# A change to a kernel

A Trainium2 kernel in Tile for eight cores. Each change is traced through the code before it is run; then its result is given, and at the end why.

## The inputs

From the reference program:

~~~python
D_MODEL = 1024
BATCH = 1
SEQ = 1024
DEPTH = 1
N_ATTN_HEADS = 8
HEAD_DIM = 64
ATTN_WIDTH = N_ATTN_HEADS * HEAD_DIM
N_CONV_GROUPS = 8
CONV_GROUP_DIM = 64
CONV_WIDTH = N_CONV_GROUPS * CONV_GROUP_DIM
CONV_KSIZE = 3
D_FF = 2816
Q_BLOCK = 128
N_SUBLAYERS = 3
N_MOD = 3
EPS = 1e-6
FFN_RES_WEIGHT = 0.5
MIX_IN_WIDTH = 3 * CONV_WIDTH + 3 * ATTN_WIDTH + 2 * D_MODEL
kernel_name = "hybrid_shortconv_stickbreaking_macaron_block"
_drawn_inputs = setup_float32
def setup_float32(seed: int = 0) -> dict:
    key = jax.random.key(0)
    ks = jax.random.split(key, 24)
    f32 = jnp.float32
    L, D = DEPTH, D_MODEL
    def nrm(k, shape, s):
        return jax.random.normal(k, shape, f32) * s
    return {
        "x": nrm(ks[0], (BATCH, SEQ, D), 1.0),
        "c": nrm(ks[1], (BATCH, D), 1.0),
        "w_ada": nrm(ks[2], (L, D, N_SUBLAYERS * N_MOD * D), 0.5 * D ** -0.5),
        "b_ada": nrm(ks[3], (L, N_SUBLAYERS * N_MOD * D), 0.02),
        "norm1_g": 1.0 + nrm(ks[4], (L, D), 0.02),
        "ffn1_w_gu": nrm(ks[5], (L, D, 2 * D_FF), D ** -0.5),
        "ffn1_w_down": nrm(ks[6], (L, D_FF, D), D_FF ** -0.5),
        "norm2_g": 1.0 + nrm(ks[7], (L, D), 0.02),
        "w_mix_in": nrm(ks[8], (L, D, MIX_IN_WIDTH), D ** -0.5),
        "b_merge": nrm(ks[9], (L, 2, D), 0.02),
        "conv_w": nrm(ks[10], (L, CONV_KSIZE, CONV_WIDTH), CONV_KSIZE ** -0.5),
        "w_conv_out": nrm(ks[11], (L, CONV_WIDTH, D), CONV_WIDTH ** -0.5),
        "w_attn_out": nrm(ks[12], (L, ATTN_WIDTH, D), ATTN_WIDTH ** -0.5),
        "w_out": nrm(ks[13], (L, D, D), D ** -0.5),
        "norm3_g": 1.0 + nrm(ks[14], (L, D), 0.02),
        "ffn2_w_gu": nrm(ks[15], (L, D, 2 * D_FF), D ** -0.5),
        "ffn2_w_down": nrm(ks[16], (L, D_FF, D), D_FF ** -0.5),
        "final_g": 1.0 + nrm(ks[17], (D,), 0.02),
    }
def setup_float32(seed=0):
    import zlib
    import numpy as np
    out = dict(_drawn_inputs(seed))
    spreads = {}
    factors = {'norm1_g': 8.0,
     'norm2_g': 7.217,
     'b_merge': 8.0,
     'norm3_g': 64.0,
     'final_g': 8.093,
     'w_attn_out': 3.04}
    for name, (base, spread) in spreads.items():
        noise = np.random.default_rng([zlib.crc32(name.encode()), seed]).standard_normal(out[name].shape)
        drawn = base * np.exp(spread * noise) if base else spread * noise
        out[name] = __import__('jax').numpy.asarray(drawn.astype(out[name].dtype))
    for name, factor in factors.items():
        out[name] = (out[name] * factor).astype(out[name].dtype)
    return out
def setup_inputs():
    return {k: jnp.asarray(v).astype(jnp.bfloat16) for k, v in setup_float32(0).items()}
~~~

## The kernel

This version passes the check below. Parts that the changes do not touch are left out, as marked.

~~~python
# ... lines 1 to 3 stand in the diff
BF = mybir.dt.bfloat16
F32 = mybir.dt.float32
ALU = mybir.AluOpType
AF = mybir.ActivationFunctionType
AX = mybir.AxisListType
GROUPS = [list(range(8))]
ALL = ("core_a", "core_b", "hbm")
P = 128
H = 64
EPS = 1e-6
HS = 2816 // 8
HT = ((0, 128), (128, 128), (256, 96))
NEG = -1.0e30
# ... lines 17 to 24 left out
def kernel(tc, ins, outs):
# ... lines 26 to 28 left out
    pidg = nc.gpsimd.partition_id()
    paced = []
    def load(out, in_, depth=0, eng=None, after=None):
        i = (eng or nc.sync).dma_start(out=out, in_=in_)
        prev = [after] if after is not None else []
        if depth:
            if len(paced) >= depth:
                prev.append(paced[-depth])
            paced.append(i)
        for p in prev:
            tc.add_manual_dep(i.ins, p.ins.name,
# ... lines 40 to 42 left out
    with (
        tc.sbuf_pool(name="wp", bufs=1) as wp,
        tc.sbuf_pool(name="ap", bufs=1) as ap,
        tc.sbuf_pool(name="sp", bufs=3) as sp,
        tc.psum_pool(name="pb", bufs=4) as pb,
        tc.psum_pool(name="pa", bufs=2) as pa,
        tc.manual_schedule(engines={mybir.EngineType.PE, mybir.EngineType.Activation, mybir.EngineType.DVE,
                                    mybir.EngineType.SP}),
    ):
        def b1(name, shape=None, dt=F32):
            return pb.tile(shape or [P, 512], dt, name=name, tag="b1")
        def b2(name):
            return pa.tile([P, 1024], F32, name=name, tag="b2")
        xr = ap.tile([P, 1024], BF, name="xr", tag="t0")
        for c in range(2):
            load(xr[:, c * 512:(c + 1) * 512], ins["x"][0, :, c * 512:(c + 1) * 512])
        craw = ap.tile([P, 1], BF, name="craw")
        load(craw[:], ins["c"][0, :].rearrange("(p o) -> p o", o=1))
        wada = wp.tile([P, 9216], BF, name="wada", tag="Wg")
        load(wada[:, 0:2048], ins["w_ada"][0, :, 0:2048])
        vec = ap.tile([P, P], BF, name="vec")
        load(vec[0:72, :], ins["b_ada"][0, :].rearrange("(j p) -> j p", p=P))
        for i, nm in enumerate(("norm1_g", "norm2_g", "norm3_g")):
            load(vec[72 + 8 * i:80 + 8 * i, :], ins[nm][0, :].rearrange("(j p) -> j p", p=P))
        load(vec[96:112, :], ins["b_merge"][0, :, :].rearrange("t (j p) -> (t j) p", p=P), eng=nc.gpsimd)
        load(vec[112:124, :], ins["conv_w"][0, :, :].rearrange("t (j p) -> (t j) p", p=P), eng=nc.gpsimd)
        fgr = ap.tile([8, P], BF, name="fgr")
        load(fgr[:], ins["final_g"][:].rearrange("(j p) -> j p", p=P), eng=nc.gpsimd)
        def load_gu(nm, tag, depth=0):
            w = wp.tile([P, 8, 2, HS], BF, name=nm + "_s", tag=tag)
            src = ins[nm][0, :, :].rearrange("(k p) (g n) -> p k g n", p=P, g=2)
            for k in range(8):
                load(w[:, k, :, :], src[:, k, :, bass.ds(pid * HS, HS)], depth)
            return w
        def load_dn(nm, tag, depth=0):
            w = wp.tile([P, 3, 1024], BF, name=nm + "_s", tag=tag)
            src = ins[nm][0, :, :]
# ... lines 80 to 83 left out
        D = 3
        wgu1 = load_gu("ffn1_w_gu", "wgu1")
        wd1 = load_dn("ffn1_w_down", "wd1", D)
        for i in range(2048, 9216, 1024):
            load(wada[:, i:i + 1024], ins["w_ada"][0, :, i:i + 1024], D)
        ident = ap.tile([P, P], BF, name="ident")
        nc.gpsimd.memset(ident[:], 0.0)
        nc.gpsimd.affine_select(out=ident[:], in_=ident[:], pattern=[[-1, P]], compare_op=ALU.not_equal,
                                fill=1.0, base=0, channel_multiplier=1)
        nhalf = ap.tile([P, 1], F32, name="nhalf")
        nc.vector.memset(nhalf[:], -0.5)
        epst = ap.tile([P, 1], F32, name="epst")
        nc.vector.memset(epst[:], EPS)
# ... lines 97 to 106 left out
        hmask = ap.tile([P, 1], F32, name="hmask")
        nc.vector.tensor_copy(hmask[:], hsel[:, bass.ds(pidv % 2, 1)])
        halo = ap.tile([P, 9, 8], F32, name="halo")
        nc.vector.memset(halo[:, 0, :], 0.0)
        tri = ap.tile([P, P], BF, name="tri")
        nc.gpsimd.affine_select(out=tri[:], in_=neg1[:], pattern=[[-1, P]], compare_op=ALU.is_gt,
                                fill=0.0, base=0, channel_multiplier=1)
        maskn = ap.tile([P, P], BF, name="maskn")
        nc.gpsimd.affine_select(out=maskn[:], in_=zer[:], pattern=[[1, P]], compare_op=ALU.is_gt,
                                fill=NEG, base=0, channel_multiplier=-1)
        scr = ap.tile([P, 1], F32, name="scr")
        def warm(n):
            ps = b1("warm")
            for i in range(n):
                nc.tensor.matmul(ps[:].rearrange("p (a b) -> p a b", a=4), lhsT=zer[:],
# ... lines 122 to 133 stand in the diff
            with tc.collective(replica_groups=GROUPS, shared_outs=[every[:]], sems=1, stream="ada" + tag) as cc:
                (recv,) = cc.sems
                inc = cc.remote_dma_broadcast_einops(every[:], mine[:], remote_sem=recv, repeat="R p f -> S p R f")
                cc.wait_inc(recv, inc, acquire=[every[:]])
            return lo, hi, every
        def ada_sum(lo, hi, every):
            red = ap.tile([P, hi - lo], F32, name="red%d" % lo)
            nc.vector.tensor_reduce(red[:], every[:].rearrange("p r f -> p f r"), AX.X, ALU.add)
            nc.vector.tensor_tensor(mod[:, lo:hi], red[:], vecT[:, lo:hi], ALU.add)
        def gscale(i):
            gs = ap.tile([P, 8], F32, name="gs%d" % i)
            nc.vector.scalar_tensor_tensor(gs[:], in0=mod[:, 24 * i + 8:24 * i + 16], scalar=1.0,
                                           in1=vecT[:, 72 + 8 * i:80 + 8 * i], op0=ALU.add, op1=ALU.mult)
            return gs
        def gate_half(i):
# ... lines 149 to 154 stand in the diff
        nc.vector.tensor_tensor_reduce(junk[:, 0:512], xr[:, 0:512], xr[:, 0:512], 1.0, 0.0, ALU.mult, ALU.add, ssq[:, 0:1])
        ms = ap.tile([P, 1], F32, name="ms")
        nc.vector.tensor_tensor(ms[:], ssq[:, 0:1], ssq[:, 1:2], ALU.add)
        nc.vector.tensor_scalar(ms[:], ms[:], 1.0 / 1024, EPS, ALU.mult, ALU.add)
        inv1 = ap.tile([P, 1], F32, name="inv1")
        nc.gpsimd.tensor_tensor(inv1[:], ms[:], nhalf[:], ALU.pow)
        warm(9)
        cact = ap.tile([P, 1], F32, name="cact")
        nc.scalar.activation(cact[:], craw[:], AF.Silu)
# ... lines 164 to 174 stand in the diff
        for c in range(2):
            pst = b1("pst", [P, 512], BF)
            for d in range(4):
                nc.tensor.transpose(pst[:, d * P:(d + 1) * P], xn[:, (4 * c + d) * P:(4 * c + d + 1) * P], ident[:])
            (nc.vector.tensor_copy, nc.scalar.copy)[c](xnf[:, c * 512:(c + 1) * 512], pst[:])
        xT = ap.tile([P, 8, P], BF, name="xT")
        pst2 = b1("pst2", [P, 1024], BF)
        for d in range(8):
            nc.tensor.transpose(pst2[:, d * P:(d + 1) * P], xr[:, d * P:(d + 1) * P], ident[:])
        nc.scalar.copy(xT[:].rearrange("p a b -> p (a b)"), pst2[:])
        psf = b1("psf", [P, 8], BF)
        nc.tensor.transpose(psf[:], fgr[:], ident[0:8, 0:8])
        ada_sum(*ada_a)
# ... lines 188 to 190 left out
        warm(4)
        def gather(src, dst, n, chunks, name):
            m = 8 // chunks
            with tc.collective(replica_groups=GROUPS, shared_outs=[dst[:, n, :, :, :]], sems=chunks, stream=name) as cc:
                incs = []
                for i in range(chunks):
                    s = slice(i * m, (i + 1) * m)
                    incs.append(cc.remote_dma_broadcast_einops(
                        dst[:, n, s, :, :], src[:, s, n * H:(n + 1) * H], remote_sem=cc.sems[i],
                        repeat="R p k f -> S p k R f"))
                for i in range(chunks):
                    cc.wait_inc(cc.sems[i], incs[i], acquire=[dst[:, n, i * m:(i + 1) * m, :, :]])
        xna = ap.tile([P, 2, 8, 8, H], BF, name="xna", tag="A2")
        for n in range(2):
            gather(xnT, xna, n, 4, "xg%d" % n)
        def mod1(n, k):
            v = xna[:, n, k, :, :].rearrange("p r f -> p (r f)")
            nc.vector.tensor_scalar(v, v, gs1[:, k:k + 1], mod[:, k:k + 1], ALU.mult, ALU.add)
        def table(func, after):
            nc.scalar.activation(scr[0:after.shape[0], :], after, func, scale=0.0, bias=epst[0:after.shape[0], :])
        def rows(n):
# ... lines 212 to 218 stand in the diff
                for k in range(8):
                    nc.tensor.matmul(ps[0:hn, :], lhsT=wgu[:, k, g, h0:h0 + hn],
# ... lines 221 to 237 stand in the diff
                    ready(k)
                for t in range(2):
                    for g in range(2):
                        nc.tensor.matmul(ps[t][g][:], lhsT=wgu[:, k, g, t * P:(t + 1) * P],
                                         rhs=u[:, 0, k, :, :].rearrange("p r f -> p (r f)"), start=k == 0, stop=k == 7)
# ... lines 243 to 255 stand in the diff
                incs = []
                pds = {}
                def mm(d, ts):
                    if d not in pds:
                        pds[d] = b1("pd")
                    for t in ts:
# ... lines 262 to 271 stand in the diff
                    copies.append(nc.scalar.copy(pf, pd[:]))
                    incs.append(cc.remote_dma_broadcast_einops(
                        recv[:, n, d, :, :], part[:], remote_sem=cc.sems[d], rearrange="R p S f -> S p R f"))
                    if d in hooks:
                        hooks[d]()
                for d in range(8):
                    cc.wait_inc(cc.sems[d], incs[d], acquire=[recv[:, n, d, :, :]])
            return copies
        def residual(n, recv, h, hprev, gh, sq, ds):
            def add(d, ysum):
                nc.vector.scalar_tensor_tensor(h[:, d, rows(n)], in0=ysum[:], scalar=gh[:, d:d + 1],
                                               in1=hprev[:, d, rows(n)], op0=ALU.mult, op1=ALU.add)
                if d % 2:
                    nc.scalar.activation(sq[:, d - 1:d + 1, :], h[:, d - 1:d + 1, rows(n)], AF.Square)
            last = None
            for d in ds:
                ysum = sp.tile([P, H], F32, name="ysum", tag="ysum", bufs=3)
                nc.vector.tensor_reduce(ysum[:], recv[:, n, d, :, :].rearrange("p r f -> p f r"), AX.X, ALU.add)
                if last is not None:
                    add(*last)
                last = (d, ysum)
            add(*last)
        def residual_pe(n, recv, h, hprev, gh, sq, d0):
            ys = b1("ys", [P, 2, H])
            for d in range(2):
                for i in range(8):
                    nc.tensor.matmul(ys[:, d, :], lhsT=ident[:], rhs=recv[:, n, d0 + d, i, :], start=i == 0, stop=i == 7)
            def rest():
                for d in range(2):
                    nc.vector.scalar_tensor_tensor(h[:, d0 + d, rows(n)], in0=ys[:, d, :], scalar=gh[:, d0 + d:d0 + d + 1],
                                                   in1=hprev[:, d0 + d, rows(n)], op0=ALU.mult, op1=ALU.add)
                nc.scalar.activation(sq[:, d0:d0 + 2, :], h[:, d0:d0 + 2, rows(n)], AF.Square)
            return rest
        def new_sq():
            return sp.tile([P, 8, H], BF, name="sq", tag="sq", bufs=2)
        def scaled(h, gs, rs):
            f = rs.stop - rs.start
            t = sp.tile([P, 8, f], F32, name="hn", tag="w2", bufs=2)
            nc.vector.tensor_tensor(t[:], h[:, :, rs], cols(gs[:], 8, f), ALU.mult)
            return t
        def inverse_rms(sq, inv, rs, after=None):
            f = rs.stop - rs.start
            pss = b2("pss")
            for d in range(8):
                nc.tensor.matmul(pss[:, 0:f], lhsT=ones[:], rhs=sq[:, d, :], start=d == 0, stop=d == 7)
            rt = sp.tile([P, H], F32, name="rt", tag="rt", bufs=2)
            nc.scalar.activation(rt[:, 0:f], pss[:, 0:f], AF.Sqrt, scale=1.0 / 1024, bias=epst[:])
            if after is not None:
                table(after, rt[:, 0:1])
# ... lines 321 to 329 stand in the diff
        hT1 = ap.tile([P, 3, 2, 512], BF, name="hT1", tag="hT")
        recv1 = ap.tile([P, 2, 8, 8, H], BF, name="recv1", tag="A4")
# ... lines 332 to 339 stand in the diff
        sq = new_sq()
        residual(0, recv1, h1, xT, gh1, sq, range(0, 4))
        gate_up(xna, wgu1, hT1, 1, 0)
        residual(0, recv1, h1, xT, gh1, sq, range(4, 8))
        gate_up(xna, wgu1, hT1, 1, 1)
        hs = scaled(h1, gs2, rows(0))
        gate_up(xna, wgu1, hT1, 1, 2)
        inverse_rms(sq, inv2, rows(0))
        modulated(0, hs, inv2, 1, u2)
        copies = down(hT1, wd1, recv1, 1, "d11")
        wmi = ins["w_mix_in"][0, :, :].rearrange("(k p) n -> p k n", p=P)
# ... lines 351 to 359 left out
        wgt = wp.tile([P, 8, 2048], BF, name="wgt", tag="Wg")
        for g in range(2):
            for k in range(8):
                load(wgt[:, k, g * 1024:(g + 1) * 1024], wmi[:, k, 3072 + g * 1024:4096 + g * 1024], D,
                     after=copies[7] if (g, k) == (0, 3) else None)
        def column(ps, w, c0, c, n, bias=None):
            if bias is not None:
                nc.tensor.matmul(ps[:, c, :], lhsT=vec[0:124, :],
                                 rhs=ident[0:124, bias + c:bias + c + 1].broadcast_to([124, H]), start=True, stop=False)
            for k in range(8):
                nc.tensor.matmul(ps[:, c, :], lhsT=w[:, k, c0 + c * P:c0 + (c + 1) * P],
# ... lines 371 to 387 stand in the diff
                pgt = b1("pgt", [P, 8, H])
                for c in range(8):
                    column(pgt, wgt, g * 1024, c, n, bias=96 + 8 * g)
                    if c == 7:
                        nc.scalar.copy(th[:, 8 * g:8 * g + 8, rows(n)], pgt[:])
                    yield
        def gate_tanh(n):
            nc.scalar.activation(th[:, :, rows(n)], th[:, :, rows(n)], AF.Tanh, scale=0.5)
        qks = ap.tile([P, 2, 4, 2, P], BF, name="qks", tag="hB")
        def qk_in(n):
            ps = [b1("pqk", [P, 4, H]) for g in range(2)]
            for g in (1, 0):
                for c in range(4):
                    column(ps[g], wqk, 512 * g, c, n)
                yield
            nc.scalar.copy(qks[:, 1, :, :, rows(n)], ps[1][:].unsqueeze(2).broadcast_to([P, 4, 2, H]))
# ... lines 404 to 418 stand in the diff
        next(qk0)
        for _ in qk_in(1):
            pass
        pv = b1("pv")
        for k in range(8):
            nc.tensor.matmul(pv[:], lhsT=u2[:, k, :], rhs=wv[:, k, :], start=k == 0, stop=k == 7)
        vs = ap.tile([P, 8, 64], BF, name="vs")
        vsc = nc.vector.tensor_copy(vs[:].rearrange("p a b -> p (a b)"), pv[:])
        qt = ap.tile([P, 8, P], BF, name="qt", tag="t0")
        kt = ap.tile([P, 8, P], BF, name="kt", tag="t1")
        vh = ap.tile([P, 8, 64], BF, name="vh")
        with tc.collective(replica_groups=GROUPS, shared_outs=[qt[:], kt[:], vh[:]], sems=3, stream="qkv") as cc:
            incs = []
            for i, (dst, src) in enumerate(((kt, qks[:, 1, :, :, :]), (qt, qks[:, 0, :, :, :]), (vh, vs[:]))):
                s = src.rearrange("p c t f -> p (c t) f") if i < 2 else src
                incs.append(cc.remote_dma_broadcast_einops(dst[:], s, remote_sem=cc.sems[i], rearrange="R p S f -> S p R f"))
            for i, dst in enumerate((kt, qt, vh)):
                cc.wait_inc(cc.sems[i], incs[i], acquire=[dst[:]])
        woo = ap.tile([P, 2, 4, 1024], BF, name="woo", tag="A2")
        wco, wao = woo[:, 0, :, :], woo[:, 1, :, :]
        for w, nm in ((wco, "w_conv_out"), (wao, "w_attn_out")):
            src = ins[nm][0, :, :].rearrange("(k p) n -> p k n", p=P)
            for k in range(4):
                load(w[:, k, :], src[:, k, :], D, after=vsc if (nm, k) == ("w_conv_out", 0) else None)
        wout = [wp.tile([P, 4, 1024], BF, name="wout0", tag="wgu1"), wp.tile([P, 4, 1024], BF, name="wout1", tag="wd1")]
        src = ins["w_out"][0, :, :].rearrange("(k p) n -> p k n", p=P)
        for k in range(8):
# ... lines 446 to 461 stand in the diff
        def banks(lo):
            return [(a, b) for a, b in ((lo, 512), (max(lo, 512), 1024)) if a < b]
        def segs(lo):
            return [(lo, lo + P)] + banks(lo + P)
        tris = ap.tile([P, 8192], BF, name="tris", tag="A4")
        spo = [sum(1024 - i * P for i in range(j)) - j * P for j in range(8)]
        sao = [4608 + sum(896 - i * P for i in range(j)) - (j + 1) * P for j in range(7)]
        att = wp.tile([P, 4608 + 4 * 1024], BF, name="att", tag="Wconv")
        def spt(j, a, b):
            return tris[:, spo[j] + a:spo[j] + b]
        def sall(j, a, b):
# ... lines 473 to 479 stand in the diff
            for a, b in segs(lo):
                diag = a == lo
                nc.tensor.matmul(ps[:, a:b], lhsT=kz[:, lo:lo + P], rhs=qf[:, a:b], start=True, stop=not diag)
                if diag:
                    nc.tensor.matmul(ps[:, a:b], lhsT=ident[:], rhs=maskn[:], start=False, stop=True)
            spf = sp.tile([P, 1024], F32, name="spf", tag="spf", bufs=2)
# ... lines 486 to 497 stand in the diff
            pass
        po = [b1("po0"), b1("po1")]
        for n in range(2):
            nc.tensor.matmul(po[n][:], lhsT=zer[:], rhs=qf[:, n * 512:(n + 1) * 512], start=True, stop=False)
        def exponent(j):
            lo = j * P
            ps = b2("pe")
            for a, b in segs(lo):
                if a > lo:
                    nc.tensor.matmul(ps[:, a:b], lhsT=neg1[:], rhs=sall(j, a, b), start=True, stop=False)
                nc.tensor.matmul(ps[:, a:b], lhsT=tri[:], rhs=spt(j, a, b), start=a == lo, stop=True)
            at = att[:, 4608 + (j % 4) * 1024:5632 + (j % 4) * 1024]
            arg = sp.tile([P, 1024], F32, name="arg", tag="spf", bufs=2)
            for a, b in (banks(lo) if j == 0 else [(lo, 1024)]):
                nc.vector.tensor_tensor(arg[:, a:b], ps[:, a:b], dt(j, a, b), ALU.add)
# ... lines 513 to 518 left out
                                 rhs=at[:, a:b], start=False, stop=j == 0)
        at = exponent(7)
        for j in range(6, -1, -1):
            nxt = exponent(j)
            if j in (5, 3):
                gate_tanh((5 - j) // 2)
            weighted(j + 1, at)
            at = nxt
        ct = [sp.tile([P, 4, P], F32, name="ct", tag="w2", bufs=2) for i in range(2)]
        yc = ap.tile([P, 4, P], BF, name="yc")
        def tap(i):
            w = vecT[:, 112 + 4 * i:116 + 4 * i].unsqueeze(2).broadcast_to([P, 4, P])
# ... lines 531 to 540 stand in the diff
                for k in range(4):
                    nc.tensor.matmul(ps[:, d, :], lhsT=w[:, k, (d0 + d) * P:(d0 + d + 1) * P], rhs=y[:, k, rows(n)],
                                     start=k == 0, stop=k == 3)
            return ps
        def gated(g, d0, ps, n):
            t = th[:, 8 * g + d0:8 * g + d0 + 4, rows(n)]
            nc.vector.scalar_tensor_tensor(t, in0=t, scalar=1.0, in1=ps[:], op0=ALU.add, op1=ALU.mult)
        def conv_out(n):
            for d0 in (0, 4):
                gated(0, d0, outproj(wco, yc, n, d0, "pya"), n)
        weighted(0, at)
        os_ = ap.tile([P, 8, P], BF, name="os_", tag="t2")
        of = os_[:].rearrange("p a b -> p (a b)")
        nc.scalar.copy(of[:, 0:512], po[0][:])
        nc.vector.tensor_copy(of[:, 512:1024], po[1][:])
        og = ap.tile([P, 8, P], BF, name="og", tag="t0")
        with tc.collective(replica_groups=GROUPS, shared_outs=[og[:]], sems=1, stream="og") as cc:
            i0 = cc.remote_dma_broadcast_einops(og[:], os_[:], remote_sem=cc.sems[0], rearrange="R p S f -> S p R f")
            cc.wait_inc(cc.sems[0], i0, acquire=[og[:]])
        og2 = ap.tile([P, 4, P], BF, name="og2")
        ogv = og[:].rearrange("p (a t) f -> p a t f", t=2)
        conv_out(0)
# ... lines 563 to 568 stand in the diff
        u3a = wp.tile([P, 2, 8, 8, H], BF, name="u3a", tag="Wconv")
# ... lines 570 to 576 stand in the diff
            pw = b1("pw", [P, 4, H])
            for d in range(d0, d0 + 4):
                for k in range(8):
                    nc.tensor.matmul(pw[:, d - d0, :], lhsT=wout[k // 4][:, k % 4, d * P:(d + 1) * P],
                                     rhs=mg[:, k, rows(n)], start=k == 0, stop=k == 7)
            hd = h2[:, d0:d0 + 4, rows(n)]
            def rest():
                w = sp.tile([P, 4, H], F32, name="rw", tag="ccs", bufs=2)
                nc.vector.tensor_tensor(w[:], pw[:], cols(gh2[:, d0:d0 + 4], 4, H), ALU.mult)
                nc.vector.tensor_tensor(hd, w[:], h1[:, d0:d0 + 4, rows(n)], ALU.add)
                nc.scalar.activation(sqs[n][:, d0:d0 + 4, :], hd, AF.Square)
            def scale():
                nc.vector.tensor_tensor(hs[n][:, d0:d0 + 4, :], hd, cols(gs3[:, d0:d0 + 4], 4, H), ALU.mult)
            return rest, scale
        for n in range(2):
            for d0 in (0, 4):
                merged(n, d0)
        table(AF.Sqrt, mg[:, 0, 0:1])
        ms = [mixed(0, 0), mixed(0, 4)]
        for i in (0, 1):
            for f in ms:
                f[i]()
# ... lines 599 to 610 stand in the diff
        inv4 = ap.tile([P, P], F32, name="inv4")
        oT = ap.tile([P, 8, P], BF, name="oT", tag="t2")
        oall = [wp.tile([H, 8, 1024], BF, name="oall0", tag="Wg"), wp.tile([32, 8, 1024], BF, name="oall1", tag="Wconv"),
                wp.tile([32, 8, 1024], BF, name="oall2", tag="Wqkv_a")]
        outv = outs[0][0, :, :].rearrange("(r p) d -> p r d", p=P)
        def write_out(i, sq, rs, after=None):
            f = rs.stop - rs.start
            nc.vector.tensor_tensor(oT[:, :, rs], h3[:, :, rs], cols(fgT[:], 8, f), ALU.mult)
            pss = b2("pso")
            for d in range(8):
                nc.tensor.matmul(pss[0:f, 0:1], lhsT=sq[:, d, :], rhs=ones[:, 0:1], start=d == 0, stop=d == 7)
            rt = sp.tile([P, H], F32, name="rt", tag="rt", bufs=2)
            nc.scalar.activation(rt[0:f, 0:1], pss[0:f, 0:1], AF.Sqrt, scale=1.0 / 1024, bias=epst[0:f, :])
            if after is not None:
                table(after, rt[0:f, 0:1])
            nc.vector.reciprocal(rt[0:f, 1:2], rt[0:f, 0:1])
            def send():
                orow = sp.tile([H, 1024], BF, name="orow", tag="w2", bufs=2)
                for c in range(2):
                    pt = b1("pt", [P, 512], BF)
                    for d in range(4):
                        nc.tensor.transpose(pt[0:f, d * P:(d + 1) * P], oT[:, 4 * c + d, rs], ident[:])
                    if c == 0:
                        nc.vector.tensor_scalar(orow[0:f, 0:512], pt[0:f, :], rt[0:f, 1:2], None, ALU.mult)
# ... lines 635 to 641 left out
        def down4(q, name, between):
            rv = recv2[:, 1, :, :, :].rearrange("p d r f -> p (d r f)")[:, q * 2048:(q + 1) * 2048]
            rv = rv.rearrange("p (c r e f) -> p c r e f", c=4, r=8, e=2)
            with tc.collective(replica_groups=GROUPS, shared_outs=[rv], sems=4, stream=name) as cc:
                incs = []
                pds = [b1("pd"), b1("pd")]
                def mm(c, e, ts):
                    d = 2 * c + e
                    for t in ts:
                        hn = HT[t][1]
                        nc.tensor.matmul(pds[c][:, e * 256:(e + 1) * 256], lhsT=wd2[0:hn, t, d * P:(d + 1) * P],
                                         rhs=hT2[0:hn, t, 1, :].rearrange("p (r f) -> p r f", f=H)[:, :, q * 32:(q + 1) * 32],
                                         start=t == 0, stop=t == 2)
                mm(0, 0, (0, 1))
                mm(1, 0, (0, 1))
                for c in range(4):
                    if c >= 2:
                        pds.append(b1("pd"))
                    mm(c, 0, (2,) if c < 2 else (0, 1, 2))
                    mm(c, 1, (0, 1, 2))
                    pd = pds[c]
                    part = sp.tile([P, 8, 2, 32], BF, name="part", tag="part", bufs=8)
                    nc.scalar.copy(part[:], pd[:].rearrange("p (e r f) -> p r e f", e=2, r=8))
                    incs.append(cc.remote_dma_broadcast_einops(
                        rv[:, c, :, :, :], part[:], remote_sem=cc.sems[c], rearrange="R p S e f -> S p R e f"))
# ... lines 667 to 669 left out
            return rv
        def reduce4(q, rv, c, sq):
            ys = b1("ys", [P, 2, 32])
            rs = slice(H + q * 32, H + (q + 1) * 32)
            for r in range(8):
                nc.tensor.matmul(ys[:].rearrange("p a b -> p (a b)"), lhsT=ident[:], rhs=rv[:, c, r, :, :].rearrange("p e f -> p (e f)"),
                                 start=r == 0, stop=r == 7)
            for e in range(2):
                d = 2 * c + e
                nc.vector.scalar_tensor_tensor(h3[:, d, rs], in0=ys[:, e, :], scalar=gh3[:, d:d + 1],
                                               in1=h2[:, d, rs], op0=ALU.mult, op1=ALU.add)
# ... lines 681 to 696 stand in the diff
        qrs = [slice(H + q * 32, H + (q + 1) * 32) for q in range(2)]
        sends = []
        def first_reduce(c):
            for x in ((0, 1), (2, 3), (), ())[c]:
                reduce4(0, ra, x, sq4[0])
            if c == 2:
                sends.append(write_out(1, sq4[0], qrs[0]))
        rb = down4(1, "d21b", first_reduce)
        reduce4(1, rb, 0, sq4[1])
        reduce4(1, rb, 1, sq4[1])
        sends[0]()
# ... lines 708 to 710 left out
~~~

## The check

Each version is built for the chip and then run in the instruction-level simulator with its race detector on. The run must end, and the outputs must be finite and agree with the reference within bounds. A version can fail by a data race, a semaphore race, a deadlock, NaN or inf, wrong values, a read of memory that it has not written, or a refusal by the build. The simulator fills memory that was never written with NaN and refuses most reads of bytes that still belong to an earlier tile. Tile gives a tile its slot at its first write; tiles of one tag take their slots in the order in which the code first writes them, while other ready work may be reordered; a deadlock over slots is found when the kernel is built.

## Change 1, to the kernel above

~~~diff
--- before.py
+++ after.py
@@ -1,3 +1,4 @@
+import itertools
 import concourse.bass as bass
 import concourse.tile as tile
 from concourse import mybir
@@ -122,12 +123,14 @@
                                  rhs=zer[:].unsqueeze(1).broadcast_to([P, 4, P]), start=True, stop=True)
         vecT = ap.tile([P, 124], F32, name="vecT")
         mod = ap.tile([P, 72], F32, name="mod")
-        def ada(lo, hi, tag):
-            n = hi - lo
+        def ada_mm(lo, hi, tag):
             ps = b1("psada" + tag)
             for j in range(lo, hi):
                 nc.tensor.matmul(ps[:, 2 * (j - lo):2 * (j - lo) + 2], lhsT=wada[:, j * P:(j + 1) * P], rhs=chl[:],
                                  start=True, stop=True)
+            return lo, hi, tag, ps
+        def ada_send(lo, hi, tag, ps):
+            n = hi - lo
             mine = ap.tile([P, n], F32, name="mine" + tag)
             nc.vector.tensor_reduce(mine[:], ps[:, 0:2 * n].rearrange("p (n t) -> p n t", t=2), AX.X, ALU.add)
             every = ap.tile([P, 8, n], F32, name="every" + tag)
@@ -149,6 +152,7 @@
             gh = ap.tile([P, 8], F32, name="gh%d" % i)
             nc.vector.tensor_scalar(gh[:], mod[:, 24 * i + 16:24 * i + 24], 0.5, None, ALU.mult)
             return gh
+        nc.scalar.activation(scr[:], epst[:], AF.Silu)
         junk = sp.tile([P, 1024], BF, name="junk", tag="w2", bufs=2)
         ssq = ap.tile([P, 2], F32, name="ssq")
         nc.scalar.activation(junk[:, 512:1024], xr[:, 512:1024], AF.Square, accum_out=ssq[:, 1:2])
@@ -164,11 +168,12 @@
         chl = ap.tile([P, 2], BF, name="chl")
         nc.vector.tensor_copy(chl[:, 0:1], cact[:])
         nc.vector.tensor_tensor(chl[:, 1:2], cact[:], chl[:, 0:1], ALU.subtract)
-        ada_a = ada(0, 16, "a")
+        ada_a = ada_mm(0, 16, "a")
         psv = b1("psv", [P, P], BF)
         nc.tensor.transpose(psv[:, 0:124], vec[0:124, :], ident[0:124, 0:124])
         xn = ap.tile([P, 1024], BF, name="xn", tag="t1")
         nc.vector.tensor_scalar(xn[:], xr[:], inv1[:, 0:1], None, ALU.mult)
+        ada_a = ada_send(*ada_a)
         nc.vector.tensor_copy(vecT[:], psv[:, 0:124])
         xnT = ap.tile([P, 8, P], BF, name="xnT", tag="t2")
         xnf = xnT[:].rearrange("p a b -> p (a b)")
@@ -212,7 +217,7 @@
             return slice(n * H, (n + 1) * H)
         def cols(v, m, f):
             return v.unsqueeze(2).broadcast_to([P, m, f])
-        def gate_up(u, wgu, hT, n, t, hooks={}, split=1):
+        def gate_up(u, wgu, hT, n, t, hooks={}, split=1, bias=None):
             h0, hn = HT[t]
             pg, pu = b1("pg"), b1("pu")
             for g, ps in ((0, pg), (1, pu)):
@@ -221,17 +226,23 @@
                                      rhs=u[:, n, k, :, :].rearrange("p r f -> p (r f)"), start=k == 0, stop=k == 7)
                     if (g, k) in hooks:
                         hooks[g, k]()
-            silu_mul(hT, n, t, pg, pu, split)
-        def silu_mul(hT, n, t, pg, pu, split=1):
+            silu_mul(hT, n, t, pg, pu, bias, split)
+        def silu_mul(hT, n, t, pg, pu, bias=None, split=1):
             hn = HT[t][1]
             sg = sp.tile([P, 512], F32, name="sg", tag="spf", bufs=2)
             f = H // split
             for q in range(split):
                 def part(v):
                     return v.rearrange("p (r f) -> p r f", f=H)[:, :, q * f:(q + 1) * f]
-                nc.scalar.activation(part(sg[0:hn, :]), part(pg[0:hn, :]), AF.Silu)
-                nc.vector.tensor_tensor(part(hT[0:hn, t, n, :]), part(pu[0:hn, :]), part(sg[0:hn, :]), ALU.mult)
-        def gate_up_first(u, wgu, hT, ready=None, hook=None):
+                o, g, u, s = part(hT[0:hn, t, n, :]), part(pg[0:hn, :]), part(pu[0:hn, :]), part(sg[0:hn, :])
+                if bias is None:
+                    nc.scalar.activation(s, g, AF.Silu)
+                    nc.vector.tensor_tensor(o, u, s, ALU.mult)
+                else:
+                    nc.scalar.activation(s, g, AF.Silu, bias=bias[0:hn, 2 * t:2 * t + 1])
+                    nc.vector.scalar_tensor_tensor(o, in0=u, scalar=bias[0:hn, 2 * t + 1:2 * t + 2], in1=s,
+                                                   op0=ALU.add, op1=ALU.mult)
+        def gate_up_first(u, wgu, hT, ready=None, hook=None, bias=None):
             ps = [[b1("pg"), b1("pu")] for t in range(2)]
             for k in range(8):
                 if ready is not None:
@@ -243,13 +254,13 @@
                 if hook is not None and k == 3:
                     hook()
             for t in range(2):
-                silu_mul(hT, 0, t, *ps[t])
+                silu_mul(hT, 0, t, *ps[t], bias=bias)
             pgu = b2("pgu")
             for g in range(2):
                 for k in range(8):
                     nc.tensor.matmul(pgu[0:96, g * 512:(g + 1) * 512], lhsT=wgu[:, k, g, 256:352],
                                      rhs=u[:, 0, k, :, :].rearrange("p r f -> p (r f)"), start=k == 0, stop=k == 7)
-            silu_mul(hT, 0, 2, pgu[:, 0:512], pgu[:, 512:1024])
+            silu_mul(hT, 0, 2, pgu[:, 0:512], pgu[:, 512:1024], bias=bias)
         def down(hT, wd, recv, n, name, hooks={}):
             copies = []
             with tc.collective(replica_groups=GROUPS, shared_outs=[recv[:, n, :, :, :]], sems=8, stream=name) as cc:
@@ -262,10 +273,10 @@
                         hn = HT[t][1]
                         nc.tensor.matmul(pds[d][:], lhsT=wd[0:hn, t, d * P:(d + 1) * P], rhs=hT[0:hn, t, n, :],
                                          start=t == 0, stop=t == 2)
-                mm(0, (0, 1))
-                mm(1, (0, 1))
+                for d in range(3):
+                    mm(d, (0, 1))
                 for d in range(8):
-                    mm(d, (2,) if d < 2 else (0, 1, 2))
+                    mm(d, (2,) if d < 3 else (0, 1, 2))
                     pd = pds[d]
                     part = sp.tile([P, 8, H], BF, name="part", tag="part", bufs=8)
                     pf = part[:].rearrange("p a b -> p (a b)")
@@ -321,9 +332,13 @@
             nc.vector.reciprocal(inv[:, rs], rt[:, 0:f])
         def modulated(n, t, inv, i, u, m=4):
             for c in range(0, 8, m):
-                w = sp.tile([P, m, H], F32, name="mw", tag="ccs", bufs=2)
-                nc.vector.tensor_tensor(w[:], t[:, c:c + m, :], inv[:, rows(n)].unsqueeze(1).broadcast_to([P, m, H]), ALU.mult)
-                nc.vector.tensor_tensor(u[:, c:c + m, rows(n)], w[:], cols(mod[:, 24 * i + c:24 * i + c + m], m, H), ALU.add)
+                uc = u[:, c:c + m, rows(n)]
+                w = uc
+                if i is not None:
+                    w = sp.tile([P, m, H], F32, name="mw", tag="ccs", bufs=2)[:]
+                nc.vector.tensor_tensor(w, t[:, c:c + m, :], inv[:, rows(n)].unsqueeze(1).broadcast_to([P, m, H]), ALU.mult)
+                if i is not None:
+                    nc.vector.tensor_tensor(uc, w, cols(mod[:, 24 * i + c:24 * i + c + m], m, H), ALU.add)
         h1 = ap.tile([P, 8, P], F32, name="h1", tag="hA")
         u2 = ap.tile([P, 8, P], BF, name="u2", tag="umod")
         inv2 = ap.tile([P, P], F32, name="inv2")
@@ -332,8 +347,9 @@
         gate_up_first(xna, wgu1, hT1, ready=lambda k: mod1(0, k))
         for k in range(8):
             mod1(1, k)
-        ada_b = ada(16, 72, "b")
-        down(hT1, wd1, recv1, 0, "d10")
+        late = []
+        down(hT1, wd1, recv1, 0, "d10", {4: lambda: late.append(ada_mm(16, 72, "b"))})
+        ada_b = ada_send(*late[0])
         ada_sum(*ada_b)
         gh1, gh2, gh3 = gate_half(0), gate_half(1), gate_half(2)
         gs2, gs3 = gscale(1), gscale(2)
@@ -371,17 +387,19 @@
                                  rhs=u2[:, k, rows(n)], start=bias is None and k == 0, stop=k == 7)
         vc = ap.tile([P, 4, P + 2], F32, name="vc")
         cbs = ap.tile([P, 4, P], F32, name="cbs")
-        def conv_in(n):
+        def conv_steps(n):
             pcc = b1("pcc", [P, 8, H])
             for c in range(8):
                 column(pcc, wcv, 512, c, n)
             ccs = sp.tile([P, 4, H], F32, name="ccs", tag="ccs", bufs=2)
             nc.scalar.copy(ccs[:], pcc[:, 0:4, :])
+            yield lambda: nc.vector.tensor_tensor(vc[:, :, 2 + n * H:2 + (n + 1) * H], pcc[:, 4:8, :], ccs[:], ALU.mult)
             pcb = b1("pcb", [P, 4, H])
             for c in range(4):
                 column(pcb, wcv, 0, c, n)
-            nc.scalar.copy(cbs[:, :, rows(n)], pcb[:])
-            return lambda: nc.vector.tensor_tensor(vc[:, :, 2 + n * H:2 + (n + 1) * H], pcc[:, 4:8, :], ccs[:], ALU.mult)
+                if c == 3:
+                    nc.scalar.copy(cbs[:, :, rows(n)], pcb[:])
+                yield
         th = ap.tile([P, 16, P], F32, name="th")
         def gate_steps(n):
             for g in range(2):
@@ -404,15 +422,18 @@
             nc.vector.tensor_copy(qks[:, 0, :, :, rows(n)], ps[0][:].unsqueeze(2).broadcast_to([P, 4, 2, H]))
             yield
         sq = new_sq()
-        vc0 = conv_in(0)
+        conv0 = conv_steps(0)
+        vc0 = next(conv0)
         residual(1, recv1, h1, xT, gh1, sq, range(4))
-        qk0 = qk_in(0)
         rest = [residual_pe(1, recv1, h1, xT, gh1, sq, d0) for d0 in (4, 6)]
         for f in rest:
             f()
+        for _ in conv0:
+            pass
+        qk0 = qk_in(0)
         hs = scaled(h1, gs2, rows(1))
+        inverse_rms(sq, inv2, rows(1), AF.Softplus)
         next(qk0)
-        inverse_rms(sq, inv2, rows(1), AF.Softplus)
         next(qk0)
         modulated(1, hs, inv2, 1, u2)
         vc0()
@@ -446,16 +467,17 @@
             load(wout[k // 4][:, k % 4, :], src[:, k, :], D)
         wgu2 = load_gu("ffn2_w_gu", "Wqkv_a", D)
         wd2 = load_dn("ffn2_w_down", "Wqkv_b", D)
-        conv_in(1)()
+        qf = qt[:].rearrange("p r f -> p (r f)")
+        kz = ap.tile([P, 1024], BF, name="kz", tag="t2")
+        nc.vector.tensor_scalar(kz[:], kt[:].rearrange("p r f -> p (r f)"), hmask[:, 0:1], None, ALU.mult)
+        conv1 = conv_steps(1)
+        next(conv1)()
         hal = ap.tile([P, 4, 2], F32, name="hal")
         nc.vector.tensor_copy(hal[:], vc[:, :, P:P + 2])
         with tc.collective(replica_groups=GROUPS, shared_outs=[halo[:, 1:9, :]], sems=1, stream="halo") as cc:
             i0 = cc.remote_dma_broadcast_einops(halo[:, 1:9, :], hal[:].rearrange("p a b -> p (a b)"),
                                                 remote_sem=cc.sems[0], repeat="R p f -> S p R f")
             cc.wait_inc(cc.sems[0], i0, acquire=[halo[:, 1:9, :]])
-        qf = qt[:].rearrange("p r f -> p (r f)")
-        kz = ap.tile([P, 1024], BF, name="kz", tag="t2")
-        nc.vector.tensor_scalar(kz[:], kt[:].rearrange("p r f -> p (r f)"), hmask[:, 0:1], None, ALU.mult)
         vv = ap.tile([P, 8, 2, 64], BF, name="vv")
         for i in range(2):
             nc.vector.tensor_copy(vv[:, :, i, :], vh[:])
@@ -473,7 +495,7 @@
             return tris[:, sao[j] + a:sao[j] + b]
         def dt(j, a, b):
             return att[:, spo[j] + a:spo[j] + b]
-        fill = (x for n in range(2) for x in gate_steps(n))
+        fill = itertools.chain(conv1, gate_steps(0), gate_steps(1))
         for j in range(7, -1, -1):
             lo = j * P
             ps = b2("pz")
@@ -486,12 +508,12 @@
             nc.scalar.activation(spf[:, lo:1024], ps[:, lo:1024], AF.Softplus, scale=0.125)
             nc.vector.scalar_tensor_tensor(dt(j, lo, 1024), in0=ps[:, lo:1024], scalar=0.125, in1=spf[:, lo:1024],
                                            op0=ALU.mult, op1=ALU.subtract)
-            nc.gpsimd.tensor_copy(spt(j, lo, 1024), spf[:, lo:1024])
+            cast = nc.gpsimd.tensor_copy(spt(j, lo, 1024), spf[:, lo:1024])
             if j > 0:
                 nc.vector.tensor_copy(sall(j - 1, lo, lo + P), spt(j, lo, lo + P))
                 if j < 7:
                     nc.vector.tensor_tensor(sall(j - 1, lo + P, 1024), sall(j, lo + P, 1024), spt(j, lo + P, 1024), ALU.add)
-            for _ in range((0, 1, 2, 3, 4, 4, 5, 5)[7 - j]):
+            for _ in range((0, 3, 3, 3, 4, 5, 5, 5)[7 - j]):
                 next(fill, None)
         table(AF.Exp, spf[:, 0:1])
         for _ in fill:
@@ -531,10 +553,11 @@
             nc.gpsimd.tensor_tensor(ct[min(i, 1)][:], vc[:, :, i:P + i], w, ALU.mult)
             if i:
                 nc.gpsimd.tensor_tensor(ct[0][:], ct[0][:], ct[1][:], ALU.add)
-        nc.gpsimd.tensor_copy(vc[:, :, 0:2], halo[:, bass.ds(pidg, 1), :].rearrange("p o (a b) -> p (o a) b", a=4))
-        for i in range(3):
-            tap(i)
-        nc.gpsimd.tensor_tensor(yc[:], cbs[:], ct[0][:], ALU.mult)
+        with tc.issue_after(cast.ins):
+            nc.gpsimd.tensor_copy(vc[:, :, 0:2], halo[:, bass.ds(pidg, 1), :].rearrange("p o (a b) -> p (o a) b", a=4))
+            for i in range(3):
+                tap(i)
+            nc.gpsimd.tensor_tensor(yc[:], cbs[:], ct[0][:], ALU.mult)
         def outproj(w, y, n, d0, name):
             ps = b1(name, [P, 4, H])
             for d in range(4):
@@ -563,6 +586,21 @@
         nc.vector.tensor_copy(og2[0:64, :, :], ogv[0:64, :, 0, :])
         nc.vector.tensor_copy(og2[64:128, :, :], ogv[64:128, :, 1, :])
         conv_out(1)
+        shl = ap.tile([P, 8, 2], BF, name="shl")
+        nc.vector.tensor_copy(shl[:, :, 0], mod[:, 48:56])
+        nc.vector.tensor_tensor(shl[:, :, 1], mod[:, 48:56], shl[:, :, 0], ALU.subtract)
+        bias3 = ap.tile([P, 6], F32, name="bias3")
+        def shift_bias(ts):
+            ps = b1("psb", [P, 4, 2])
+            hn = HT[ts[-1]][1]
+            for i, t in enumerate(ts):
+                for g in range(2):
+                    for k in range(8):
+                        nc.tensor.matmul(ps[0:hn, 2 * i + g, :], lhsT=wgu2[:, k, g, t * P:t * P + hn], rhs=shl[:, k, :],
+                                         start=k == 0, stop=k == 7)
+            n = 2 * len(ts)
+            nc.vector.tensor_reduce(bias3[0:hn, 2 * ts[0]:2 * ts[0] + n], ps[0:hn, 0:n, :], AX.X, ALU.add)
+        shift_bias((0, 1))
         h2 = ap.tile([P, 8, P], F32, name="h2", tag="hB")
         inv3 = ap.tile([P, P], F32, name="inv3")
         u3 = ap.tile([P, 8, P], BF, name="u3", tag="t0")
@@ -570,7 +608,7 @@
         mg = ap.tile([P, 8, P], BF, name="mg", tag="t1")
         def merged(n, d0):
             gated(1, d0, outproj(wao, og2, n, d0, "pyb"), n)
-            nc.vector.tensor_tensor(mg[:, d0:d0 + 4, rows(n)], th[:, d0:d0 + 4, rows(n)], th[:, 8 + d0:12 + d0, rows(n)], ALU.add)
+            (nc.vector, nc.gpsimd)[n].tensor_tensor(mg[:, d0:d0 + 4, rows(n)], th[:, d0:d0 + 4, rows(n)], th[:, 8 + d0:12 + d0, rows(n)], ALU.add)
         hs = [sp.tile([P, 8, H], F32, name="hn", tag="w2", bufs=2) for n in range(2)]
         sqs = [new_sq() for n in range(2)]
         def mixed(n, d0):
@@ -599,12 +637,13 @@
         ms = [mixed(1, 0)]
         inverse_rms(sqs[0], inv3, rows(0))
         ms.append(mixed(1, 4))
-        modulated(0, hs[0], inv3, 2, u3)
+        modulated(0, hs[0], inv3, None, u3)
         gather(u3, u3a, 0, 4, "ug0")
         for i in (0, 1):
             for f in ms:
                 f[i]()
-        warm(10)
+        shift_bias((2,))
+        warm(5)
         hT2 = ap.tile([P, 3, 2, 512], BF, name="hT2", tag="hT")
         recv2 = ap.tile([P, 2, 8, 8, H], BF, name="recv2", tag="A4")
         h3 = ap.tile([P, 8, P], F32, name="h3", tag="hA")
@@ -681,16 +720,16 @@
             nc.scalar.activation(sq[:, 2 * c:2 * c + 2, :], h3[:, 2 * c:2 * c + 2, rs], AF.Square)
         def norm3_rest():
             inverse_rms(sqs[1], inv3, rows(1), AF.Silu)
-            modulated(1, hs[1], inv3, 2, u3)
+            modulated(1, hs[1], inv3, None, u3)
             gather(u3, u3a, 1, 4, "ug1")
-        gate_up_first(u3a, wgu2, hT2, hook=norm3_rest)
+        gate_up_first(u3a, wgu2, hT2, hook=norm3_rest, bias=bias3)
         down(hT2, wd2, recv2, 0, "d20")
         sq = new_sq()
         residual(0, recv2, h3, h2, gh3, sq, range(0, 8))
-        gate_up(u3a, wgu2, hT2, 1, 0)
+        gate_up(u3a, wgu2, hT2, 1, 0, bias=bias3)
         emit0 = write_out(0, sq, rows(0), AF.Silu)
-        gate_up(u3a, wgu2, hT2, 1, 1, {(1, 0): emit0})
-        gate_up(u3a, wgu2, hT2, 1, 2, split=2)
+        gate_up(u3a, wgu2, hT2, 1, 1, {(1, 0): emit0}, bias=bias3)
+        gate_up(u3a, wgu2, hT2, 1, 2, split=2, bias=bias3)
         table(AF.Sqrt, hT2[0:96, 2, 1, 0:1])
         sq4 = [sp.tile([P, 8, 32], BF, name="sq4", tag="sq", bufs=2) for q in range(2)]
         ra = down4(0, "d21a", lambda c: None)
~~~

### Trace

1. The diff, hunk by hunk.
 - `itertools` is imported.
 - `ada` splits into `ada_mm` (b1 bank `psada`) and `ada_send` (DVE reduce, broadcast).
 - A Silu on `scr` is added. The send of "a" moves behind `xn`.
 - `gate_up`, `silu_mul` and `gate_up_first` gain `bias`.
 - `down` opens three `pd` banks ahead instead of two. `modulated` gains `i is None`, writing `u` directly.
 - `ada_mm(16, 72, "b")` becomes a hook of `down` at d = 4.
 - `conv_in` becomes the generator `conv_steps` (`pcc`, `ccs`, `pcb`, `cbs`). The order of the `residual_pe`, conv, qk and `inverse_rms` calls changes.
 - `kz` (tag t2) moves up. Only the first part of conv 1 runs before attention; the rest heads the `fill` chain, whose counts change to `(0, 3, 3, 3, 4, 5, 5, 5)`.
 - The GpSimd conv taps go under `issue_after(cast.ins)`.
 - `shl`, `bias3` and `shift_bias` are new. `merged` for n = 1 adds on GpSimd. `warm(10)` becomes `warm(5)`. The second FFN passes `bias3`.

2. `ada_mm` and `ada_send`. The tuple `lo, hi, tag, ps` is unpacked by `ada_send(*ada_a)`, whose return `lo, hi, every` feeds `ada_sum`. For "b", columns 0 to 111 of one bank are written. In `down`, does the extra bank starve `pd`? At d = 4 `psadab` takes one of four b1 slots; pd5, pd6 and pd7 rotate through the other three, each freed by `nc.scalar.copy(pf, pd[:])`. The three early banks pd0 to pd2 leave one slot for pd3, and pd0 is copied before that. No bank is short.

3. The Silu on `scr` reads `epst`, written by the earlier memset. `scr` itself is only a scratch output in the printed lines.

4. Bias arguments. `silu_mul(hT, n, t, pg, pu, bias, split)` matches the new parameter order, and `gate_up_first` passes `bias=bias` by name. For t = 2, `bias[0:96, 4:5]` and `[0:96, 5:6]` are read. `scalar_tensor_tensor` has one PSUM tensor (`u`) and one SBUF tensor (`s`), within the Trainium skill's PSUM page limit of one PSUM tensor input for a VectorE instruction.

5. `shift_bias`. `shl` holds the high and low halves of `mod[:, 48:56]`, and `wgu2[:, k, g, ...]` carries the same (k p) split. `shift_bias((0, 1))` fills `bias3[0:128, 0:4]`; `shift_bias((2,))` fills `bias3[0:96, 4:6]`, before `gate_up_first`. The groups in the bank run one after another, each ended before the next start. A later start clears bits and not data, as the PSUM page states, so earlier sums survive. `modulated(..., None, u3)` drops the shift, and the bias restores its product with the weights. Values agree.

6. First conv. `pcc` holds a slot until `vc0()`. The two `ys`, then `pcb`, fill the four b1 slots; the two `pqk` take the `ys` slots, freed by `f()` on DVE. `qk_in(1)` takes the slots of `pcc` and `pcb`, after `vc0()` and the ACT copy. `ccs` holds one of two slots while the `mw` tiles of `modulated(1)` pass one at a time through the other. `inverse_rms` before `next(qk0)` depends only on `sq`, already written by then in code order. This part runs through.

7. GpSimd. The `mg` add has SBUF operands only (`th`, `mg`). The taps read `vc`, `halo` and `cbs`; `cbs` for n = 1 is written by ACT in the fill, and the tile dependency orders it. `cast` is the j = 0 copy, which needs none of the taps.

8. Second conv: what does its delayed tail keep alive? `next(conv1)()` runs up to the first yield: `pcc`, `ccs`, the `vc` product. Left over are four `column(pcb, wcv, 0, c, n)` calls, one per yield, c = 0 to 3, all reading `wcv`. The counts by j:
 - j = 7: 0 steps.
 - j = 6: 3 steps, so c = 0, 1, 2.
 - j = 5: 3 steps, the first being c = 3 with the copy to `cbs`.
 So the last read of `wcv` stands on PE behind the j = 5 score matmuls.

9. Whose bytes does the loop write meanwhile? `att = wp.tile([P, 4608 + 4 * 1024], BF, name="att", tag="Wconv")`, in a pool with `bufs=1`. Its first write is `dt(7, 896, 1024)`, the DVE `scalar_tensor_tensor` at j = 7. It needs the slot's previous owner released, which requires all of that owner's accessors. The definition of `wcv` lies in the left-out lines 351 to 359. What is printed: `wcv` is the conv weight and is used until this point, and the tag called "Wconv" has no printed user before `att`. The wp tags "Wqkv_a" and "Wqkv_b" are likewise first seen here on later tiles, `wgu2` and `wd2`, beside the unseen `wqk` and `wv`. The reading that `wcv` holds "Wconv" is an inference, not a printed fact; the remaining steps take it.

10. Does a wait for `wcv` close a loop? The scores use `ps = b2("pz")`, with `pa` at `bufs=2`.
 - j = 7: pz7 takes one slot. Softplus reads it; the DVE op that writes `dt(7)` reads it too.
 - j = 6: pz6 takes the other slot. PE then issues columns c = 0, 1, 2; they need `wcv`, `u2` and a b1 bank, all available.
 - j = 5: pz5 needs pz7's slot. pz7 is released only after `dt(7)` has read it. `dt(7)` cannot get `att` until `wcv` is released. `wcv` is released only after column c = 3. Column c = 3 comes after pz5 in the PE order.
 Could PE take c = 3 before pz5? `tc.manual_schedule` names PE, so code order holds there. Could pz6's slot come free first? Its reader `dt(6)` writes the same `att` and stands behind `dt(7)` on DVE. Any other b2 tile? The `pss` of `inverse_rms` is done, and adding a third slot is not in the code. The cycle is pz5, `dt(7)`, `wcv` release, c = 3, pz5.

11. In the old code `conv_in(1)()` put all four columns before the loop, and the fill read only `wgt` (tag "Wg"), so `att` had no such wait. With three steps at j = 6 the tail is one column too long for the two b2 banks.

12. Weighing. Bias, bank and GpSimd checks closed. The cycle of step 10 is met on every schedule, since PE and DVE keep code order, and such a slot cycle is found at the build. It rests on the unseen tag of `wcv`, which is the residual doubt. The forecast is a deadlock over slots.

Verdict before the run: it deadlocks (chance of passing: 14 in 100).

### Result

The version deadlocked.

~~~text
concourse.bass_interp.DeadlockException: Deadlock detected!
Tile og_1706 (needed by I-1708, InstRemoteDMABroadcastHostgenTriggerAnt from kernel.py::580) is waiting for a slot of tag 't0' of pool 'ap' (bufs=1); all of that tag's slots are held by qt_1077.
Tile att_1202 (needed by I-1208, InstTensorScalarPtr from kernel.py::509) is waiting for a slot of tag 'Wconv' of pool 'wp' (bufs=1); all of that tag's slots are held by wcv_708.
Tile pz_1246 (needed by I-1247, InstMatmult from kernel.py::504) is waiting for a slot of tag 'b2' of pool 'pa' (bufs=2); all of that tag's slots are held by pz_1203, pz_1211.
If the tiles on a line above must be live at the same time, raise bufs= for their tag or give some of them another tag.
Core 0, ins I-1210, InstTensorCopy from kernel.py::513 deadlocked waiting for instruction I-1208, InstTensorScalarPtr from kernel.py::509 to start in instruction I-1210
Core 0, ins I-1217, InstTensorScalarPtr from kernel.py::509 deadlocked waiting for instruction I-1210, InstTensorCopy from kernel.py::513 to start in instruction I-1217
Core 0, ins I-1219, InstTensorCopy from kernel.py::513 deadlocked waiting for instruction I-1217, InstTensorScalarPtr from kernel.py::509 to start in instruction I-1219
Core 0, ins I-1220, InstTensorTensor from kernel.py::515 deadlocked waiting for instruction I-1210, InstTensorCopy from kernel.py::513 to complete in instruction I-1220
Core 0, ins I-1220, InstTensorTensor from kernel.py::515 deadlocked waiting for instruction I-1219, InstTensorCopy from kernel.py::513 to start in instruction I-1220
Core 0, ins I-1248, InstMatmult from kernel.py::506 deadlocked waiting for instruction I-1247, InstMatmult from kernel.py::504 to start in instruction I-1248
Core 0, ins I-1249, InstMatmult from kernel.py::504 deadlocked waiting for instruction I-1248, InstMatmult from kernel.py::506 to start in instruction I-1249
[cut]
~~~

## Trying a fix

Step 10 found it. The message shows att_1202 (needed by I-1208) waiting for tag Wconv, held by wcv_708, and pz_1246 (needed by I-1247) waiting for pz_1203, pz_1211. All four remaining wcv columns must precede pz5; a fourth step at j = 6 supplies that.

~~~diff
--- before.py
+++ after.py
@@ -514,5 +514,5 @@
                 if j < 7:
                     nc.vector.tensor_tensor(sall(j - 1, lo + P, 1024), sall(j, lo + P, 1024), spt(j, lo + P, 1024), ALU.add)
-            for _ in range((0, 3, 3, 3, 4, 5, 5, 5)[7 - j]):
+            for _ in range((0, 4, 2, 3, 4, 5, 5, 5)[7 - j]):
                 next(fill, None)
         table(AF.Exp, spf[:, 0:1])
~~~

Four steps at j = 6 put column c = 3 behind pz6, which has the second b2 bank, so wcv is released before pz5 waits. The copy of pcb to cbs follows on ACT and needs nothing from dt(7). The counts still total 28, and the fill is drained after the loop. The residual risk is a fault in bias3, shift_bias, the taps or the hook in down that the build's deadlock hid; their traced values and banks agree. Chance of passing: 88 in 100.

The patched version passed the check.

The run confirms that a fourth step at j = 6 cures the fault; the patched version was not run on a chip. The delayed conv tail stays in the loop; only column c = 3, with its copy to `cbs`, moves from j = 5 to j = 6. The forecast's "the second b2 bank" is the second slot: a `[P, 1024]` F32 tile takes 4 KiB per partition, two banks.

## Why change 1 failed

The rule that decides the case comes from the check and the message: a tile gets its slot at its first write, and a slot is reused only after the old tile's last access. On PE and DVE `tc.manual_schedule` keeps the code order, so no reordering could pull the last `wcv` read forward. Before the change, `conv_in(1)()` finished all its columns before the loop's first write of `att`.

On a chip. The build stops while the instructions are being ordered, so no program exists and nothing reaches a chip.

The trace in hindsight. The forecast was right, by the real cause; steps 8 to 10 decided it. Step 9 rested on left-out lines for the tag of `wcv`; the message settles that doubt.

Step 11 is false in "the fill read only `wgt`": each gate column also reads `u2`, and its bias matmul reads `vec` and `ident`. The finding does not change, because none of these is the tile that blocks `att`. Its "two b2 banks" are two slots of two banks each; the count of slots in step 10 is right. Step 6 is also false in "depends only on `sq`": `inverse_rms` reads `ones` and `epst` too, but its earlier call for `rows(0)` reads both already, so the order holds. The trace named no second fault, and the patched version showed none.

To carry over. When a change defers matmuls into a later loop, find the last read of their weight tile and compare it with the first write of the next tile of that tag. Then count whether the loop's PSUM slots let the fixed PE order reach that last read.
